# A change to a kernel

A Trainium2 kernel in raw Bass. Each change is traced through the code before it is run; then its result is given, and at the end why.

## The inputs

From the reference program:

~~~python
D_MODEL = 1024
BATCH = 1
SEQ = 512
DEPTH = 1
DEC_BATCH = 8
DEC_SEQ = 4
PAST_LEN = 4096
PAGE_SIZE = 128
D_CONV = D_MODEL // 2
D_ATTN = D_MODEL - D_CONV
HEAD_DIM = 64
N_HEADS = D_ATTN // HEAD_DIM
N_KV = 2
GQA_R = N_HEADS // N_KV
N_BR = 3
CONV_W = 3
BLK = 64
N_SEL = 16
WINDOW = 512
WIN_QB = 128
NW = WINDOW // WIN_QB
SEL_QC = 32
CMP_HID = HEAD_DIM
D_FF = ((8 * D_MODEL // 3) + 127) // 128 * 128
KV_W = 2 * N_KV * HEAD_DIM
D_IN = 3 * D_CONV + D_ATTN + 3 * KV_W + N_BR * N_HEADS
ALPHA = (2.0 * DEPTH) ** 0.25
BETA = (8.0 * DEPTH) ** -0.25
SCALE = HEAD_DIM ** -0.5
LN_EPS = 1e-5
NEG = -1e30
FORCE = 1e4
kernel_name = 'hybrid_shortconv_nsa_macaron_deepnorm_step'
_drawn_inputs = setup_inputs
def setup_inputs(seed: int = 0) -> dict:
    key = jax.random.key(seed)
    ks = iter(jax.random.split(key, 40))
    def nrm(shape, scale):
        return jax.random.normal(next(ks), shape, jnp.float32) * scale
    n_pages = PAST_LEN // PAGE_SIZE
    n_phys = (5 * DEC_BATCH * n_pages + 3) // 4
    win_rows = min(WINDOW, PAST_LEN)
    d = D_MODEL
    inp = {}
    inp['x_prompt'] = nrm((BATCH, SEQ, d), 1.0)
    inp['x_sample'] = nrm((DEC_BATCH, DEC_SEQ, d), 1.0)
    inp['cache_cmp_kv'] = nrm((DEPTH, n_phys, PAGE_SIZE, 2, N_KV, HEAD_DIM), 1.0)
    inp['cache_sel_kv'] = nrm((DEPTH, n_phys, PAGE_SIZE, 2, N_KV, HEAD_DIM), 1.0)
    inp['state_win_kv'] = nrm((DEPTH, DEC_BATCH, win_rows, 2, N_KV, HEAD_DIM), 1.0)
    inp['state_conv'] = nrm((DEPTH, DEC_BATCH, CONV_W - 1, D_CONV), 1.0)
    perm = jax.random.permutation(next(ks), n_phys)
    inp['page_table'] = perm[:DEC_BATCH * n_pages].reshape(DEC_BATCH, n_pages).astype(jnp.int32)
    inp['ffa_gate'] = nrm((DEPTH, d, D_FF), d ** -0.5)
    inp['ffa_up'] = nrm((DEPTH, d, D_FF), d ** -0.5)
    inp['ffa_down'] = nrm((DEPTH, D_FF, d), BETA * D_FF ** -0.5)
    inp['ln1_g'] = 1.0 + nrm((DEPTH, d), 0.02)
    inp['ln1_b'] = nrm((DEPTH, d), 0.02)
    inp['w_in'] = nrm((DEPTH, d, D_IN), d ** -0.5)
    inp['b_in'] = nrm((DEPTH, D_IN), 0.02)
    inp['w_conv'] = nrm((DEPTH, CONV_W, D_CONV), CONV_W ** -0.5)
    inp['cmp_w1'] = nrm((DEPTH, 2, BLK, HEAD_DIM, CMP_HID), (BLK * HEAD_DIM) ** -0.5)
    inp['cmp_w2'] = nrm((DEPTH, 2, CMP_HID, HEAD_DIM), CMP_HID ** -0.5)
    inp['cmp_pe'] = nrm((DEPTH, BLK, 2, HEAD_DIM), 0.1)
    inp['w_out'] = nrm((DEPTH, d, d), BETA * d ** -0.5)
    inp['ln2_g'] = 1.0 + nrm((DEPTH, d), 0.02)
    inp['ln2_b'] = nrm((DEPTH, d), 0.02)
    inp['ffb_gate'] = nrm((DEPTH, d, D_FF), d ** -0.5)
    inp['ffb_up'] = nrm((DEPTH, d, D_FF), d ** -0.5)
    inp['ffb_down'] = nrm((DEPTH, D_FF, d), BETA * D_FF ** -0.5)
    inp['ln3_g'] = 1.0 + nrm((DEPTH, d), 0.02)
    inp['ln3_b'] = nrm((DEPTH, d), 0.02)
    return inp
def setup_inputs(seed=0):
    import zlib
    import numpy as np
    out = dict(_drawn_inputs(seed))
    spreads = {}
    factors = {'cache_cmp_kv': 3.346,
     'cache_sel_kv': 5.694,
     'cmp_pe': 6.684,
     'ln2_g': 2.789,
     'ln2_b': 2.91,
     'ln3_g': 2.86,
     'ln3_b': 2.806}
    for name, (base, spread) in spreads.items():
        noise = np.random.default_rng([zlib.crc32(name.encode()), seed]).standard_normal(out[name].shape)
        drawn = base * np.exp(spread * noise) if base else spread * noise
        out[name] = __import__('jax').numpy.asarray(drawn.astype(out[name].dtype))
    for name, factor in factors.items():
        out[name] = (out[name] * factor).astype(out[name].dtype)
    return out
~~~

## The kernel

This version passes the check below. Parts that the changes do not touch are left out, as marked.

~~~python
from contextlib import ExitStack
import concourse.bass as bass
from concourse import mybir
F32 = mybir.dt.float32
F32R = mybir.dt.float32r
BF16 = mybir.dt.bfloat16
I32 = mybir.dt.int32
ALU = mybir.AluOpType
ACT = mybir.ActivationFunctionType
AX = mybir.AxisListType.X
DS = bass.ds
D = 1024
SEQ = 512
NB = 8
NQ = 4
NS = NB * NQ
T = SEQ + NS
HALF = T // 2
# ... lines 19 to 21 left out
FH = FT // 2
DC = 512
HD = 64
G = 2
R = 4
NH = G * R
BR = 3
BLK = 64
PAGE = 128
NPG = 32
NPHYS = 320
NBLK = NPG * 2
KVW = 256
# ... lines 35 to 48 left out
OFF_G = OFF_KV + 3 * KVW
# ... lines 50 to 53 left out
USES = {"ffa": (0, 0), "proj": (FT, FT), "out": (FT + 12, FT + 11), "ffb": (FT + 16, FT + 15)}
FILLS = {"ffa": (0, 0), "proj": (FT, FT), "out": (FT + 24, FT + 22), "ffb": (FT + 36, FT + 34)}
# ... lines 56 to 68 stand in the diff
C_REC = C_M1
C_F = 120
class Steps:
    def __init__(self, eng, sem):
        self.eng, self.sem, self.n, self.i = eng, sem, 0, None
# ... lines 74 to 77 left out
    def settle(self):
        if self.i is None:
            self.eng.wait_ge(self.sem, self.n)
        else:
            i, first, per, start = self.i
            self.eng.wait_ge(self.sem, (i - first) * per + self.n)
# ... lines 84 to 90 left out
def trunk(nc, x_prompt, x_sample, cache_cmp, cache_sel, state_win, state_conv, page_table,
# ... lines 92 to 95 left out
    with ctx:
        def sb(name, shape, dt=F32, stack=ctx):
            return stack.enter_context(nc.sbuf_tensor(name, shape, dt))
# ... lines 99 to 103 left out
        mean_w = sb("mean_w", [128, 128])
        eps = sb("eps", [128, 1])
        par = sb("par", [128, 96])
        x = sb("x", [128, KC, T])
        pages_sb = sb("pages_sb", [1, NB * NPG], I32)
# ... lines 109 to 115 stand in the diff
        new_mask = sb("new_mask", [128, 2, NS], BF16)
        qbd = sb("qbd", [128, NB, NS])
        qn = [sb(f"qn{n}", [128, NS]) for n in range(2)]
# ... lines 119 to 123 left out
        selneg = sb("selneg", [128, 2, NBLK], BF16)
# ... lines 125 to 131 left out
        w1p = sb("w1p", [128, 2, HD, HD], F32, up)
        up.close()
# ... lines 134 to 151 stand in the diff
        hl = sb("hl", [128, FH, T], F32R, ffn)
        draw = [sb(f"draw{n}", [128, FH, 128], F32, ffn) for n in range(2)]
# ... lines 154 to 207 left out
        ring = ExitStack()
        ghi = [sb(f"ghi{n}", [128, KC, 128], F32R, ring) for n in range(2)]
# ... lines 210 to 216 stand in the diff
        cb = sb("cb", [128, NB, 2, OB], F32, mid)
        pcs = sb("pcs", [128, 2, NBLK], F32, mid)
        pct = sb("pct", [64, 2, 128], F32, mid)
        imp = sb("imp", [128, 2, NBLK], F32, mid)
        rest = sb("rest", [128, 2, NBLK], F32, mid)
        gt = sb("gt", [128, 2, NBLK], F32, mid)
        eq = sb("eq", [128, 2, NBLK], F32, mid)
        pre = sb("pre", [128, 2, NBLK], F32, mid)
# ... lines 225 to 236 left out
        ps = ctx.enter_context(nc.psum_tensor("ps", [128, 8, 512], F32))
# ... lines 238 to 240 left out
        small_in_psum, par_ready = sem("small_in_psum"), sem("par_ready")
# ... lines 242 to 250 left out
        sq_ready, var_ready, std_ready = sem("sq_ready"), sem("var_ready"), sem("std_ready")
        scaled, normed, norm_hi, norm_lo = sem("scaled"), sem("normed"), sem("norm_hi"), sem("norm_lo")
        z_out = [sem("z_out0"), sem("z_out1")]
# ... lines 254 to 261 stand in the diff
                 "dma_page1_pool", "hidx_in_psum", "pads_ready", "hid_operand_ready", "hidp_in_psum", "hidp_ready",
                 "kcp_in_psum", "kcp_ready", "rep_in_psum", "vbd_ready", "spt_in_psum", "spt_by_act", "spt_by_dve",
# ... lines 264 to 272 left out
        def count_from_one(eng, sems):
            for s in sems:
                eng.sem_inc(s, ONE)
        def page_loads(eng, dst, at, first, pool, landed):
            for j in range(0, UP, 8):
                _, numbers = nc.values_load_multi_w_load_instructions(
                    pages_sb[0:1, DS(first + j, 8)], engines=[eng.engine], min_val=0, max_val=NPHYS - 1,
                    skip_runtime_bounds_check_because="the DMA itself checks its bounds")
                for k, page in enumerate(numbers):
                    eng.dma_start(dst[:, DS(at + (j + k), 1), :], pool[0, DS(page, 1)].rearrange("o p c g d -> p o (c g d)")
# ... lines 283 to 293 stand in the diff
            rows.append((R_BC, b_in[0, 0:OFF_Q].rearrange("(a b) -> a b", b=128)))
            rows.append((R_BKV, b_in[0, OFF_KV:OFF_G].rearrange("(a b) -> a b", b=128)))
            rows.append((R_WC, w_conv[0].rearrange("i (a b) -> (i a) b", b=128)))
            for row, src in rows:
                sp.dma_start(prow[row:row + src.shape[0], :], src).then_inc(dma_par, 16)
            for g in range(G):
                sp.dma_start(prow[R_BQ:R_BQ + R, g * HD:g * HD + HD],
                             b_in[0, OFF_Q + g * R * HD:OFF_Q + (g + 1) * R * HD].rearrange("(r d) -> r d", d=HD)
# ... lines 302 to 325 stand in the diff
                    with sp.Fori(0, FH) as i:
                        for s, w in enumerate((gate, up)):
                            col = sp.snap((i + half * FH) * 128)
                            free = sp.snap(i + (USES[phase][s] + half * FH + ONE))
                            sp.wait_ge(w_lo[s], free)
                            sp.dma_start(graw[s][:], w[0].rearrange("(k p) f -> p k f", p=128)[:, :, DS(col, 128)]
                                         ).then_inc(dma_w[s], 16)
                    if n == 0 and half == 0:
                        sp.wait_ge(q["kc_in_psum"], GROUPS)
                    with sp.Fori(0, KC // 2) as i:
                        for s in range(2):
                            col = sp.snap((2 * i + s) * 128)
                            free = sp.snap(i + ((2 * n + half) * (KC // 2) + ONE))
                            sp.wait_ge(d_lo[s], free)
                            sp.dma_start(draw[s][:], down_w[0, half * FH * 128:(half + 1) * FH * 128, :].rearrange(
                                "(k p) f -> p k f", p=128)[:, :, DS(col, 128)]).then_inc(dma_d[s], 16)
            ffn_loads(0, ffa_gate, ffa_up, ffa_down)
            w_in_k = w_in[0].rearrange("(k p) f -> p k f", p=128)
            for t in range(NT):
                s = t % 2
                sp.wait_ge(w_lo[s], USES["proj"][s] + t // 2 + ONE)
                for part in range(2):
# ... lines 348 to 350 left out
                    else:
                        wide = BR * NH if t == NT - 1 else 128
# ... lines 353 to 357 left out
            for c in range(2):
                for h in range(2):
                    sp.dma_start(w1p[h * BLK:(h + 1) * BLK, c, :, :], cmp_w1[0, c]).then_inc(q["dma_cmp_w"], 16)
# ... lines 361 to 366 left out
            sp.dma_start(p_conv[0, 0], ctok[NS - 2:NS, 0, :]).then_inc(q["state_stored"], 16)
# ... lines 368 to 370 left out
            for j, (prompt, sample) in enumerate(((p_cmp, s_cmp), (p_sel, s_sel), (p_win, s_win))):
# ... lines 372 to 375 left out
                if j < 2:
                    sp.dma_start(sample[0].rearrange("n q c g d -> (n q) (c g d)"),
                                 kvtok[0:NS, QT, 2 * j:2 * j + 2, :]).then_inc(stored, 16)
# ... lines 379 to 384 left out
            def sample_loads(b, i):
                sp.dma_start(win[b][:], state_win[0, DS(i * 2 + b, 1)].rearrange("o (c p) k g d -> p (o c) (k g d)", p=128)
                             ).then_inc(q[f"dma_win{b}"], 16)
                with sp.Fori(0, 2 - b) as k:
                    page_loads(sp, pages[b], k * UP, k * UP + (i * 2 + b) * NPG, cache_sel, q[f"dma_page{b}"])
# ... lines 390 to 392 left out
            sample_loads(1, 0)
            sp.wait_ge(stored, 16 * n_stored)
# ... lines 395 to 401 stand in the diff
            for t in range(KC):
                s = t % 2
# ... lines 404 to 406 left out
                cols = slice(t * 128, (t + 1) * 128)
# ... lines 408 to 414 left out
            for t in range(QT + 1):
# ... lines 416 to 419 left out
                else:
                    sp.dma_start(y_sample.rearrange("n q d -> (n q) d"), yout[0:NS, t, :]).then_inc(stored, 16)
# ... lines 422 to 425 left out
        def _(pool):
            steps = Steps(pool, pool_step)
            pool.memset(prow, 0.0).then_inc(prow_clear, 1)
            steps(pool.memset(ident[:], 0.0))
# ... lines 430 to 438 stand in the diff
            steps(pool.memset(blk_neg[:], 0.0))
            steps(pool.memset(blk_ok[:], 1.0))
# ... lines 441 to 456 left out
            def residual(n):
                for k in range(KC):
                    pool.wait_ge(norm_lo, n * KC + k + 1)
                    pool.tensor_scalar(x[:, k, :], x[:, k, :], ALPHA, None, ALU.mult).then_inc(q["residual"], 1)
# ... lines 461 to 470 left out
            def taps(cols, source):
                for tap in (2, 1, 0):
                    for t in range(4):
# ... lines 474 to 479 left out
                        if tap < 2 and t % 2:
                            steps.settle()
                            for k in range(2):
                                z = zc[:, 8 + t - 1 + k, cols][:, first:]
                                steps(pool.tensor_tensor(z, z, tap_u[k][:, cols][:, first:], ALU.add))
                            steps.settle()
                    steps.settle()
            taps(slice(0, SEQ), lambda t, tap: (zc[:, 4 + t, 0:SEQ - (2 - tap)], 2 - tap))
            pool.wait_ge(q["gates_ready"], 1)
            taps(slice(SEQ, T), lambda t, tap: (sext[:, t, :, tap:tap + NQ], 0))
# ... lines 490 to 501 stand in the diff
        @block.tensor
        def _(pe):
            count_from_one(pe, (*d_used, q["s_pv0"], q["s_pv1"], q["pv"], q["s_scores"], q["s_probs_t"]))
            def product(out, hi, lo, xhi, xlo, chunks, parts=None, last_h=None):
                last = None
                for k in range(chunks):
                    if parts is not None:
                        pe.wait_ge(norm_lo, parts + k + 1)
# ... lines 510 to 520 left out
            nc.tensor.transpose(ps[:, 7, 0:128], prow, ident[:]).then_inc(small_in_psum, 1)
            pe.wait_ge(dma_x, 32)
            for k in range(KC):
                if k == 3:
                    pe.wait_ge(par_ready, 1)
                if k >= 4:
                    pe.wait_ge((q["x_by_act"], q["x_by_dve"])[k % 2], (k - 4) // 2 + 1)
                b = 2 * (k % 4)
                for t in range(QT):
                    nc.tensor.transpose(ps[:, b, t * 128:(t + 1) * 128], xin[:, t, k * 128:(k + 1) * 128], ident[:])
                nc.tensor.transpose(ps[:, b + 1, 0:NS], xin_s[:, k * 128:(k + 1) * 128],
                                    ident[0:NS, 0:NS]).then_inc(xt_in_psum, 1)
# ... lines 533 to 558 stand in the diff
                for half in range(2):
                    before = n * FT + half * FH
                    def tile(i, parts=None):
                        for s, (done, bank) in enumerate(((sg_ready, 0), (ht_ready, 2))):
                            pe.wait_ge(w_lo[s], i + (uses[s] + half * FH + 1) + ONE)
                            if parts is None:
                                pe.wait_ge(done, i + before + ONE)
                            product(ps[:, bank:bank + 2, :], ghi[s], glo[s], xh, xl, KC, parts if s == 0 else None
# ... lines 567 to 581 left out
            def norm_products(n):
                pe.wait_ge(csum_step, (KC + 1) * (n + 1))
                for h in range(2):
                    nc.tensor.matmul(ps[:, h, 0:HALF], mean_w[:], csum[:, h * HALF:(h + 1) * HALF],
                                     start=True, stop=True).then_inc(mean_ready, 1)
                for h in range(2):
                    for k in range(KC):
                        if k % 4 == 0:
                            pe.wait_ge(sq_ready, 4 * n + 2 * h + k // 4 + 1)
# ... lines 591 to 610 stand in the diff
            compressed(GROUPS - 1)
            pe.wait_ge(q["x_lo"], KC // 2)
            pe.wait_ge(q["kc_ready"], GROUPS)
# ... lines 614 to 644 left out
            pe.wait_ge(q["qbd_ready"], 1)
# ... lines 646 to 669 left out
            pe.wait_ge(q["pcs_ready"], 1)
# ... lines 671 to 674 left out
            last.then_inc(q["imp_in_psum"], 1)
            pe.wait_ge(q["dma_cmp_w"], 16 * 8)
            pe.wait_ge(q["hid_operand_ready"], 1)
            for d in range(0, HD, 4):
                for c in range(2):
                    for h in range(2):
                        part = slice(c * 64 + h * 32, c * 64 + h * 32 + 32)
# ... lines 682 to 685 left out
            pe.wait_ge(q["pct_ready"], 1)
# ... lines 687 to 699 left out
            pe.wait_ge(q["hidp_ready"], 1)
# ... lines 701 to 708 left out
            pe.wait_ge(q["pct_ready"], 1)
# ... lines 710 to 793 left out
            def keys_t(b, i, n):
                pe.wait_ge(q[f"dma_page{b}"], (i + 1) * ((2 - b) * UP * 16))
                if b == 1:
                    pe.wait_ge(q["dma_page1_pool"], (i + 1) * (UP * 16))
# ... lines 798 to 894 left out
        def _(act):
            count_from_one(act, (sg_ready, hh_ready, q["kt_by_act"], q["s_probs"], q["s_pt_act"]))
            def split_w(s, use, fills):
                act.wait_ge(dma_w[s], fills)
                act.wait_ge(w_used[s], use)
                act.activation(ghi[s][:], graw[s][:], ACT.Copy).then_inc(w_hi[s], 1)
            def split_d(s, use):
# ... lines 902 to 915 stand in the diff
                for half in range(2):
                    before = n * FT + half * FH
                    def copy_h(j):
                        act.wait_ge(ht_ready, j + (before + 1) + ONE)
                        act.activation(hh[:, DS(j, 1), :], ht[:], ACT.Copy).then_inc(hh_ready, 1)
# ... lines 921 to 940 left out
            def norm_scale(n):
# ... lines 942 to 949 left out
                for h in range(2):
                    hs = slice(h * HALF, (h + 1) * HALF)
                    act.wait_ge(var_ready, 2 * n + h + 1)
                    act.activation(rstd[:, hs], ps[:, 2 + h, 0:HALF], ACT.Sqrt, bias=eps[:]).then_inc(std_ready, 1)
                g, b = R_LN + 16 * n, R_LN + 16 * n + 8
                affine = lambda out, part, k: act.activation(out, part, ACT.Identity, scale=par[:, g + k:g + k + 1],
                                                             bias=par[:, b + k:b + k + 1])
# ... lines 957 to 961 left out
                else:
                    for h in range(2):
                        for k in range(KC):
                            if k % 4 == 0:
# ... lines 966 to 993 stand in the diff
                        act.activation(xh[:, k:k + 2, :], x[:, k:k + 2, :], ACT.Copy).then_inc(q["x_hi"], 1)
            act.wait_ge(q["kc_in_psum"], GROUPS)
# ... lines 996 to 999 left out
            def z_result(dst, col, s, i, func=ACT.Identity):
                act.wait_ge(w_used[s], i + (USES["proj"][s] + 1))
                act.activation(dst.rearrange("p o (h t) -> p (o h) t", h=2), ps[:, 2 * s:2 * s + 2, 0:HALF], func,
                               bias=par[:, DS(col, 1)]).then_inc(z_out[s], 1)
# ... lines 1004 to 1015 left out
            for nh in range(2):
                last = act.activation(pcs[:, nh, :], ps[:, 0, nh * NBLK:(nh + 1) * NBLK], ACT.Exp,
                                      bias=small[:, C_NCM + nh:C_NCM + nh + 1],
                                      accum_out=small[:, C_CSUM + nh:C_CSUM + nh + 1])
            last.then_inc(q["ecmp_ready"], 1)
            act.wait_ge(q["maxima_ready"], 2)
            for k in range(4):
                last = act.activation(pnew[:, k, :], ps[:, 1, k * NS:(k + 1) * NS], ACT.Exp,
                                      bias=small[:, C_NNM + k:C_NNM + k + 1],
                                      accum_out=small[:, C_NSUM + k:C_NSUM + k + 1])
# ... lines 1026 to 1032 stand in the diff
            act.activation(w_cmp, w_cmp, ACT.Exp).then_inc(q["ep_ready"], 1)
            act.wait_ge(q["op_in_psum"], 1)
            act.activation(po[:], ps[:, 4:8, :], ACT.Copy).then_inc(q["op_ready"], 1)
            units = [(t, br) for t in range(QT) for br in range(2)]
            U = len(units)
            def prompt_head(r):
                act.wait_ge(q["s_pv0"], r + ONE)
                act.wait_ge(q["s_pv1"], r + ONE)
                for j in range(U + 2):
# ... lines 1042 to 1048 left out
                    if j < U:
                        t, br = units[j]
                        act.wait_ge(q["negmax"], r * U + (j + 1))
                        for g in range(G):
                            col = 2 * j + g
# ... lines 1054 to 1071 left out
            def probs_t_s(b, i, n):
                act.wait_ge(q["s_probs_t"], n + 1 + ONE)
                act.activation(pwt[:, 4:8, :].rearrange("p k t -> p (k t)"), ps[:, 6, :], ACT.Copy)
                act.activation(pwt[:, 8, :], ps[:, 7, 256:384], ACT.Copy).then_inc(q["s_pt_act"], 1)
# ... lines 1076 to 1087 left out
            act.activation(xh[:, R:KC, :], yconv[:], ACT.Copy).then_inc(q["at_hi"], 1)
            act.wait_ge(q["o_added"], R)
            act.activation(xh[:, 0:R, 0:SEQ], po[:], ACT.Copy).then_inc(q["at_hi"], 1)
# ... lines 1091 to 1105 left out
            for t in range(QT + 1):
                w = 128 if t < QT else NS
                act.wait_ge(q["y_in_psum"], t + 1)
                act.activation(yout[0:w, t, 0:512], ps[0:w, 4 + 2 * (t % 2), :], ACT.Copy).then_inc(q["y_by_act"], 1)
        @block.vector
        def _(dve):
# ... lines 1112 to 1114 left out
                dve.wait_ge(w_hi[s], use + 1)
                dve.tensor_tensor(glo[s][:], graw[s][:], ghi[s][:].bitcast(F32), ALU.subtract).then_inc(w_lo[s], 1)
# ... lines 1117 to 1123 stand in the diff
            steps(dve.tensor_reduce(small[:, F:F + 32].rearrange("p (x q) -> p x q", q=NQ), by_head, AX, ALU.add))
            dve.tensor_reduce(fold[:], ident[:].rearrange("p (c r) -> p r c", c=CH), AX, ALU.add)
            steps.settle()
            dve.tensor_copy(same[:].rearrange("p (x r q) -> p x r q", r=R, q=NQ),
                            small[:, F:F + 32].rearrange("p (x o q) -> p x o q", o=1, q=NQ).broadcast_to([128, 8, R, NQ]))
            steps(dve.tensor_reduce(small[:, 0:NQ], ident[:, 0:NS].rearrange("p (x q) -> p q x", q=NQ), AX, ALU.add))
            steps(dve.tensor_reduce(small[:, 16:32].rearrange("p (n q) -> p n q", q=NQ),
                                    ident[:].rearrange("p (n x q) -> p n q x", n=4, q=NQ), AX, ALU.add))
# ... lines 1132 to 1138 left out
            for nh in range(2):
                last = dve.tensor_scalar(new_mask[:, nh, 16 * nh:16 * nh + 16], small[:, 32:48], -1.0, -NEG,
                                         ALU.add, ALU.mult)
            last.then_inc(q["masks_ready"], 1)
            dve.wait_ge(small_in_psum, 1)
            dve.tensor_copy(par[:], ps[:, 7, 0:96]).then_inc(par_ready, 1)
            for k in range(1, KC, 2):
                dve.wait_ge(xt_in_psum, k + 1)
# ... lines 1147 to 1176 stand in the diff
                    for j in range(KC // 2):
                        part = slice(2 * j, 2 * j + 2)
                        dve.wait_ge(q["x_hi"], j + 1)
                        dve.tensor_tensor(xl[:, part, :], x[:, part, :], xh[:, part, :].bitcast(F32), ALU.subtract
                                          ).then_inc(q["x_lo"], 1)
                        dve.wait_ge(q["x_lo"], j + 1)
                        steps(dve.tensor_scalar(x[:, part, :], x[:, part, :], ALPHA, None, ALU.mult))
                    steps.settle()
            def ffn_values(n):
                uses = USES[("ffa", "ffb")[n]]
                for half in range(2):
                    before = n * FT + half * FH
                    def gated(j):
# ... lines 1190 to 1193 left out
                        dve.tensor_tensor(ht[:].rearrange("p (h t) -> p h t", h=2), ps[:, 2:4, 0:HALF],
                                          sg[:].rearrange("p (h t) -> p h t", h=2), ALU.mult).then_inc(ht_ready, 1)
# ... lines 1196 to 1235 left out
            def norm_values(n):
# ... lines 1237 to 1246 left out
                for h in range(2):
# ... lines 1248 to 1250 left out
                    if n == 2:
                        steps.settle()
                        wide = rstd[:, hs].rearrange("p (o t) -> p o t", o=1).broadcast_to([128, 4, HALF])
                        for k in range(0, KC, 4):
                            dve.tensor_tensor(x[:, k:k + 4, hs], x[:, k:k + 4, hs], wide, ALU.mult).then_inc(scaled, 1)
                if n < 2:
# ... lines 1257 to 1262 left out
                    for k in range(KC):
                        dve.tensor_tensor(x[:, k, :], x[:, k, :], rstd[:], ALU.mult).then_inc(scaled, 1)
# ... lines 1265 to 1282 left out
            for h in range(2):
                rows = slice(h * BLK, (h + 1) * BLK)
# ... lines 1285 to 1299 left out
            last.then_inc(q["qbd_ready"], 1)
            dve.wait_ge(q["ctok_in_psum"], 1)
            dve.tensor_copy(ctok[:, 0, :], ps[0:NS, 2, :])
            dve.tensor_copy(ctok[:, 1, :], ps[0:NS, 3, :]).then_inc(q["ctok_ready"], 1)
# ... lines 1304 to 1310 left out
            dve.wait_ge(q["ecmp_ready"], 1)
            steps(dve.reciprocal(small[:, C_CSUM:C_CSUM + 2], small[:, C_CSUM:C_CSUM + 2]))
            steps.settle()
            for nh in range(2):
                last = dve.tensor_scalar(pcs[:, nh, :], pcs[:, nh, :], small[:, C_CSUM + nh:C_CSUM + nh + 1], None,
                                         ALU.mult)
            last.then_inc(q["pcs_ready"], 1)
            dve.wait_ge(q["gates_in_psum"], 1)
            dve.tensor_copy(gate_s[:].rearrange("p k n -> p (k n)"), ps[:, 2, 0:BR * R * NS])
            dve.tensor_copy(sext[:, :, :, 0:2], ps[:, 3, 128:192].rearrange("p (t n i) -> p t n i", t=4, i=2))
            steps(dve.tensor_copy(gate_p[:], ps[:, 3, 0:128].rearrange("p (t k) -> p t k", t=QT)[:, :, 0:BR * NH]))
            steps.settle()
            dve.engine_nop().then_inc(q["gates_ready"], 1)
# ... lines 1324 to 1331 stand in the diff
            both = range(2)
            cand = [imp[:, nh, mid_blocks] for nh in both]
# ... lines 1334 to 1378 left out
            dve.tensor_copy(pnt[:].rearrange("p k r -> p (k r)"), ps[0:NS, 1, :]).then_inc(q["pnewt_ready"], 1)
# ... lines 1380 to 1395 left out
            wide = mx.rearrange("p (x o) -> p x o", o=1).broadcast_to([128, 32, 8])
            steps(dve.tensor_reduce(mx, by_row, AX, ALU.max)); steps.settle()
            dve.tensor_tensor(by_row, by_row, wide, ALU.subtract).then_inc(q["sp_shifted"], 1)
# ... lines 1399 to 1408 left out
            dve.tensor_tensor(by_row, by_row, wide, ALU.mult).then_inc(q["pp_ready"], 1)
# ... lines 1410 to 1421 left out
            def prompt_head(r):
# ... lines 1423 to 1445 left out
                dve.tensor_tensor(po[:, DS(r, 1), :], ps[:, 6:7, :], po[:, DS(r, 1), :], ALU.add).then_inc(q["o_added"], 1)
# ... lines 1447 to 1501 left out
            dve.tensor_scalar(cbf[:, :, OB - 1], neg_all[:], 1.0 / CH, None, ALU.mult).then_inc(q["cb_scaled"], 1)
# ... lines 1503 to 1548 left out
            dve.tensor_tensor(out_o, out_o, sum_o[:, 2], ALU.add).then_inc(q["os_ready"], 1)
# ... lines 1550 to 1552 left out
            def add_out(t):
# ... lines 1554 to 1556 left out
                dve.tensor_tensor(xt, ps[:, 2 * s:2 * s + 2, 0:HALF], xt, ALU.add).then_inc(q["out_added"], 1)
                dve.wait_ge(q["out_added"], t + 1)
                dve.wait_ge(csum_step, KC + 1 + t + 1)
                dve.tensor_tensor(csum[:], x[:, t, :], csum[:], ALU.add).then_inc(csum_step, 1)
# ... lines 1561 to 1596 left out
~~~

## The check

Each version is built for the chip and then run in the instruction-level simulator with its race detector on. The run must end, and the outputs must be finite and agree with the reference within bounds. A version can fail by a data race, a semaphore race, a deadlock, NaN or inf, wrong values, a read of memory that it has not written, or a refusal by the build. The simulator fills memory that was never written with NaN and refuses most reads of bytes that still belong to an earlier tile.

## Change 1, to the kernel above

~~~diff
--- before.py
+++ after.py
@@ -56,13 +56,15 @@
 PER_FILL = {"ffa": 1, "proj": 2, "out": 3, "ffb": 1}
 NT = ZC + ZR
 UP = NPG // 2
-PARTS = ((0, 1, 2), (3, 4, 5), (6, 7, 8), (9, 10, 11), (15, 12, 13, 14))
-FIRST = (3, 0, 3, 0, 2)
-GROUPS = len(PARTS)
+BATCHES = ((0, 1), (2, 3), (4, 5), (6,), (7,))
+FIRST = (0, 4, 0, 4, 6)
+GROUPS = len(BATCHES)
 PLACE = UP * KVW
 PLACES0 = 2 * KC * T - 2 * PLACE
-GW = 4 * 2 * UP
-SPAN = PLACES0 + 6 * PLACE + 2 * HD * 128 + 2 * 2 * G * GW
+W1_AT = PLACES0 + 8 * PLACE
+HID_AT = W1_AT + 2 * HD * HD
+HIDW = G * 2 * NBLK
+SPAN = HID_AT + 2 * HIDW
 ONE = 1
 C_NCM, C_CSUM, C_M1, C_M2, C_CNT, C_NNM, C_NSUM, C_PNM, C_PSUM = 0, 2, 4, 20, 36, 38, 42, 46, 62
 C_MX = 82
@@ -109,7 +111,7 @@
         kc_all = sb("kc_all", [128, NB, NBLK])
         vc_all = sb("vc_all", [64, NB, 128])
         w2 = sb("w2", [128, 2, HD])
-        hid_bias = sb("hid_bias", [128, 3])
+        hid_bias = sb("hid_bias", [128, 1])
         same = sb("same", [128, 128])
         fold = sb("fold", [128, NS])
         win_mask = sb("win_mask", [128, 128], BF16)
@@ -134,18 +136,15 @@
         first = ExitStack()
         span = sb("span", [128, SPAN], F32, first)
         first.close()
-        place = [span[:, PLACES0 + k * PLACE:PLACES0 + (k + 1) * PLACE] for k in range(6)]
-        cpages = [span[:, PLACES0 + at * PLACE:PLACES0 + (at + len(parts)) * PLACE].rearrange("p (a c) -> p a c", c=KVW)
-                  for at, parts in zip(FIRST, PARTS)]
-        xin = place[0].rearrange("p (t d) -> p t d", d=D)
-        w1 = span[:, PLACES0 + PLACE:PLACES0 + 3 * PLACE].rearrange("p (c d h) -> p c d h", c=2, d=HD)
-        prow = place[5][:, 0:128]
-        xin_s = place[5][0:NS, 128:128 + D]
-        at = PLACES0 + 6 * PLACE
-        wbd = span[:, at:at + 2 * HD * 2 * HD].rearrange("p (c d a h) -> p c d a h", c=2, d=HD, a=2)
-        at += 2 * HD * 2 * HD
-        hid = [span[:, at + k * 2 * G * GW:at + (k + 1) * 2 * G * GW].rearrange(
-            "p (c g u b) -> p c g u b", c=2, g=G, u=4) for k in range(2)]
+        place = [span[:, PLACES0 + k * PLACE:PLACES0 + (k + 1) * PLACE] for k in range(8)]
+        cpages = [span[:, PLACES0 + at * PLACE:PLACES0 + (at + 2 * len(batches)) * PLACE].rearrange(
+            "p (a c) -> p a c", c=KVW) for at, batches in zip(FIRST, BATCHES)]
+        xin = place[7].rearrange("p (t d) -> p t d", d=D)
+        prow = place[6][:, 0:128]
+        xin_s = place[6][0:NS, 128:128 + D]
+        w1 = span[:, W1_AT:HID_AT].rearrange("p (c d h) -> p c d h", c=2, d=HD)
+        hid = [span[:, HID_AT + k * HIDW:HID_AT + (k + 1) * HIDW].rearrange("p (g n b) -> p g n b", g=G, b=NBLK)
+               for k in range(2)]
         page0 = sb("page0", [128, 2 * KC * T])
         ffn = ExitStack()
         hh = sb("hh", [128, FH, T], F32R, ffn)
@@ -210,7 +209,6 @@
         glo = [sb(f"glo{n}", [128, KC, 128], F32R, ring) for n in range(2)]
         graw = [sb(f"graw{n}", [128, KC, 128], F32, ring) for n in range(2)]
         pe_sb = sb("pe_sb", [128, 2, HD], F32, ring)
-        pe_sum = sb("pe_sum", [128, 2, HD], F32, ring)
         ring.close()
         mid = ExitStack()
         po = sb("po", [128, R, SEQ], F32, mid)
@@ -254,8 +252,8 @@
         tok_in_psum, tok_out = sem("tok_in_psum"), sem("tok_out")
         stored = sem("stored")
         names = ("dma_first", "dma_cmp_w", "dma_cpage0", "dma_cpage1", "hid_in_psum", "hid_ready", "kc_in_psum",
-                 "kc_ready", "wbd_by_act", "wbd_by_dve", "zeros_ready", "x_by_act", "x_by_dve", "x_hi", "x_lo",
-                 "pe_summed", "bias_ready", "qbd_ready", "ecmp_ready", "pcs_ready", "imp_in_psum", "pct_ready",
+                 "kc_ready", "x_by_act", "x_by_dve", "x_hi", "x_lo",
+                 "pe_in_psum", "bias_ready", "qbd_ready", "ecmp_ready", "pcs_ready", "imp_in_psum", "pct_ready",
                  "ocs_in_psum", "ocs_ready", "sel_ready", "selt_in_psum", "selt_ready", "s_small_in_psum",
                  "maxima_ready", "pnew_ready", "pnewt_in_psum", "pnewt_ready", "onew_in_psum", "onew_ready",
                  "gates_in_psum", "gates_ready", "dma_conv", "u_ready", "conv_ready", "ctok_in_psum", "ctok_ready",
@@ -283,11 +281,18 @@
                                   ).then_inc(landed, 16)
         def group_loads(eng, g, k0, k1):
             with eng.Fori(k0, k1) as k:
-                page_loads(eng, cpages[g], k * UP, (k + (PARTS[g][k0] - k0)) * UP, cache_cmp, q[f"dma_cpage{g % 2}"])
+                page_loads(eng, cpages[g], k * UP, (k + 2 * BATCHES[g][0]) * UP, cache_cmp, q[f"dma_cpage{g % 2}"])
         @block.sync
         def _(sp):
+            sp.dma_start(pages_sb[:], page_table.rearrange("(a n) g -> a (n g)", a=1)).then_inc(q["dma_first"], 16)
             sp.dma_start(xin, x_prompt[0].rearrange("(t p) d -> p t d", p=128)).then_inc(dma_x, 16)
             sp.dma_start(xin_s, x_sample.rearrange("n q d -> (n q) d")).then_inc(dma_x, 16)
+            for h in range(2):
+                rows = slice(h * BLK, (h + 1) * BLK)
+                for c in range(2):
+                    sp.dma_start(w1[rows, c, :, :], cmp_w1[0, c]).then_inc(q["dma_cmp_w"], 16)
+                sp.dma_start(w2[rows, :, :], cmp_w2[0].rearrange("c h d -> h c d")).then_inc(q["dma_first"], 16)
+            sp.dma_start(pe_sb[0:BLK, :, :], cmp_pe[0]).then_inc(q["dma_first"], 16)
             sp.wait_ge(prow_clear, 1)
             rows = [(R_LN + 8 * n, a[0].rearrange("(a b) -> a b", b=128))
                     for n, a in enumerate((ln1_g, ln1_b, ln2_g, ln2_b, ln3_g, ln3_b))]
@@ -302,24 +307,15 @@
                              ).then_inc(dma_par, 16)
             sp.dma_start(prow[R_BG:R_BG + 1, 0:BR * NH],
                          b_in[0, OFF_G:OFF_G + BR * NH].rearrange("(a b) -> a b", a=1)).then_inc(dma_par, 16)
-            sp.dma_start(pages_sb[:], page_table.rearrange("(a n) g -> a (n g)", a=1)).then_inc(q["dma_first"], 16)
-            for h in range(2):
-                rows = slice(h * BLK, (h + 1) * BLK)
-                for c in range(2):
-                    sp.dma_start(w1[rows, c, :, :], cmp_w1[0, c]).then_inc(q["dma_cmp_w"], 16)
-                sp.dma_start(w2[rows, :, :], cmp_w2[0].rearrange("c h d -> h c d")).then_inc(q["dma_first"], 16)
-                sp.dma_start(pe_sb[rows, :, :], cmp_pe[0]).then_inc(q["dma_first"], 16)
-            sp.wait_ge(q["dma_first"], 16 * 5)
-            group_loads(sp, 0, 0, 2)
-            sp.wait_ge(q["pe_summed"], 1)
+            sp.wait_ge(q["dma_first"], 16 * 4)
+            group_loads(sp, 0, 2, 4)
+            sp.wait_ge(par_ready, 1)
             sp.wait_ge(q["x_by_act"], KC // 2)
             sp.wait_ge(q["x_by_dve"], KC // 2)
             group_loads(sp, 1, 0, 2)
             for g in range(2, GROUPS):
-                sp.wait_ge(q["hid_in_psum"], g - 1)
-                group_loads(sp, g, len(PARTS[g]) - 3, len(PARTS[g]) - 1)
-            sp.wait_ge(q["hid_in_psum"], GROUPS - 1)
-            group_loads(sp, GROUPS - 1, 0, 1)
+                sp.wait_ge(q["hid_in_psum"], min(g - 1, 2))
+                group_loads(sp, g, 0, len(BATCHES[g]))
             def ffn_loads(n, gate, up, down_w):
                 phase = ("ffa", "ffb")[n]
                 for half in range(2):
@@ -395,7 +391,7 @@
             with sp.Fori(1, NB // 2) as i:
                 for b in range(2):
                     free = sp.snap(i + ONE)
-                    sp.wait_ge(q["dma_first"], 16 * 5)
+                    sp.wait_ge(q["dma_first"], 16 * 4)
                     sp.wait_ge(q[f"s_pv{b}"], free)
                     sample_loads(b, i)
             w_o = w_out[0]
@@ -430,9 +426,6 @@
             steps(pool.memset(causal[:], 0.0))
             pool.memset(mean_w[:], 1.0 / D).then_inc(const_ready, 1)
             pool.memset(eps[:], EPS).then_inc(const_ready, 1)
-            pool.memset(wbd[:, 1], 0.0).then_inc(q["zeros_ready"], 1)
-            for tile in hid:
-                pool.memset(tile, 0.0).then_inc(q["zeros_ready"], 1)
             for tile in (qbd, win_mask):
                 pool.memset(tile[:], 0.0)
             pool.memset(new_mask[:], NEG)
@@ -490,12 +483,12 @@
             pool.tensor_tensor(yconv[:], zc[:, 0:4, :], zc[:, 8:12, :], ALU.mult).then_inc(q["conv_ready"], 1)
             pool.wait_ge(q["hidp_in_psum"], 1)
             pool.memset(qs[:], 0.0).then_inc(q["pads_ready"], 1)
-            pool.wait_ge(q["dma_first"], 16 * 5)
+            pool.wait_ge(q["dma_first"], 16 * 4)
             pool.wait_ge(q["conv_ready"], 1)
             page_loads(pool, pages[1], UP, NPG + UP, cache_sel, q["dma_page1_pool"])
             with pool.Fori(1, NB // 2) as i:
                 free = pool.snap(i + ONE)
-                pool.wait_ge(q["dma_first"], 16 * 5)
+                pool.wait_ge(q["dma_first"], 16 * 4)
                 pool.wait_ge(q["s_pv1"], free)
                 page_loads(pool, pages[1], UP, i * (2 * NPG) + (NPG + UP), cache_sel, q["dma_page1_pool"])
             residual(1)
@@ -533,26 +526,28 @@
             def hidden_cached(g):
                 if g >= 2:
                     pe.wait_ge(q["hid_ready"], g - 1)
-                pe.wait_ge(q[f"dma_cpage{g % 2}"], sum(len(PARTS[k]) for k in range(g % 2, g + 1, 2)) * UP * 16)
+                wide = len(BATCHES[g]) * NPG * G
+                pe.wait_ge(q[f"dma_cpage{g % 2}"], sum(len(BATCHES[k]) for k in range(g % 2, g + 1, 2)) * NPG * 16)
                 for d in range(HD):
-                    for c in range(2):
-                        col = c * 128 + d
+                    for h, c in ((0, 0), (1, 1), (0, 1), (1, 0)):
+                        rows, col = slice(h * BLK, (h + 1) * BLK), c * 128 + d
                         last = nc.tensor.matmul(
-                            ps[:, 2 * (g % 2) + c, 0:len(PARTS[g]) * UP * G], wbd[:, c, d, :, :].rearrange("p a h -> p (a h)"),
-                            cpages[g][:, :, col:col + HD + 1:HD], start=(d == 0), stop=(d == HD - 1))
+                            ps[c * HD:(c + 1) * HD, 2 * (g % 2) + h, 0:wide], w1[rows, c, d, :],
+                            cpages[g][rows, :, col:col + HD + 1:HD].rearrange("p a g -> p g a"),
+                            start=(d == 0), stop=(d == HD - 1))
                 last.then_inc(q["hid_in_psum"], 1)
             def compressed(p):
                 pe.wait_ge(q["hid_ready"], p + 1)
                 if p >= 2:
                     pe.wait_ge(q["kc_ready"], p - 1)
+                many = len(BATCHES[p])
                 for g in range(G):
-                    nc.tensor.matmul(ps[g * HD:(g + 1) * HD, 4 + p % 2, 0:32 * len(PARTS[p])], w2[:, 0, :],
-                                     hid[p % 2][:, 0, g, 0:len(PARTS[p]), :].rearrange("p u b -> p (u b)"), start=True, stop=True)
-                for k, part in enumerate(PARTS[p]):
-                    rows = slice(part % 2 * 32, part % 2 * 32 + 32)
+                    nc.tensor.matmul(ps[g * HD:(g + 1) * HD, 4 + p % 2, 0:NBLK * many], w2[0:HD, 0, :],
+                                     hid[p % 2][0:HD, g, 0:many, :].rearrange("p n b -> p (n b)"), start=True, stop=True)
+                for k in range(many):
                     for g in range(G):
-                        last = nc.tensor.matmul(ps[rows, 6 + p % 2, k * 128 + g * HD:k * 128 + (g + 1) * HD],
-                                                hid[p % 2][:, 1, g, k, :], w2[:, 1, :], start=True, stop=True)
+                        last = nc.tensor.matmul(ps[0:NBLK, 6 + p % 2, k * 128 + g * HD:k * 128 + (g + 1) * HD],
+                                                hid[p % 2][HD:128, g, k, :], w2[HD:128, 1, :], start=True, stop=True)
                 last.then_inc(q["kc_in_psum"], 1)
             def ffn_products(n):
                 uses = USES[("ffa", "ffb")[n]]
@@ -591,20 +586,16 @@
                         last = nc.tensor.matmul(ps[:, 2 + h, 0:HALF], mean_w[:], sq[:, k, h * HALF:(h + 1) * HALF],
                                                 start=(k == 0), stop=(k == KC - 1))
                     last.then_inc(var_ready, 1)
-            pe.wait_ge(q["dma_first"], 16 * 5)
+            pe.wait_ge(q["dma_first"], 16 * 4)
+            pe.wait_ge(q["dma_cmp_w"], 16 * 4)
             pe.wait_ge(q["x_by_act"], KC // 2)
             pe.wait_ge(q["x_by_dve"], KC // 2)
-            pe.wait_ge(q["pe_summed"], 1)
-            for c in range(2):
-                for h in range(2):
-                    rows = slice(h * HD, (h + 1) * HD)
-                    last = nc.tensor.matmul(ps[rows, 7, c:c + 1], pe_sum[rows, c, :], mean_w[rows, 0:1],
-                                            start=True, stop=True)
-            last.then_inc(small_in_psum, 1)
-            pe.wait_ge(q["wbd_by_act"], 1)
-            pe.wait_ge(q["wbd_by_dve"], 1)
+            for d in range(HD):
+                for c in range(2):
+                    last = nc.tensor.matmul(ps[c * HD:(c + 1) * HD, 7, 0:1], w1[0:BLK, c, d, :], pe_sb[0:BLK, c, d:d + 1],
+                                            start=(d == 0), stop=(d == HD - 1))
+            last.then_inc(q["pe_in_psum"], 1)
             hidden_cached(0)
-            pe.wait_ge(q["bias_ready"], 1)
             for g in range(1, GROUPS):
                 hidden_cached(g)
                 compressed(g - 1)
@@ -902,14 +893,13 @@
                 act.wait_ge(dma_d[s], use * 16 + 16)
                 act.wait_ge(d_used[s], use + ONE)
                 act.activation(dhi[s][:], draw[s][:], ACT.Copy).then_inc(d_hi[s], 1)
+            act.wait_ge(q["dma_first"], 16 * 4)
+            group_loads(act, 0, 0, 2)
             for k in range(0, KC, 2):
                 act.wait_ge(xt_in_psum, k + 1)
                 b = 2 * (k % 4)
                 act.activation(x[:, k, 0:SEQ], ps[:, b, :], ACT.Copy)
                 act.activation(x[:, k, SEQ:T], ps[:, b + 1, 0:NS], ACT.Copy).then_inc(q["x_by_act"], 1)
-            act.wait_ge(q["dma_cmp_w"], 16 * 4)
-            act.wait_ge(q["zeros_ready"], 4)
-            act.activation(wbd[BLK:128, :, :, 1, :], w1[BLK:128], ACT.Copy).then_inc(q["wbd_by_act"], 1)
             def ffn_gates(n):
                 phase = ("ffa", "ffb")[n]
                 uses, fills = USES[phase], FILLS[phase]
@@ -966,28 +956,25 @@
                                 act.wait_ge(scaled, KC * n + 2 * h + k // 4 + 1)
                             part = x[:, k, h * HALF:(h + 1) * HALF]
                             affine(part, part, k).then_inc(normed, 1)
-            act.wait_ge(q["dma_first"], 16 * 5)
+            act.wait_ge(par_ready, 1)
             act.wait_ge(q["x_by_act"], KC // 2)
             act.wait_ge(q["x_by_dve"], KC // 2)
-            group_loads(act, 0, 2, 3)
-            act.wait_ge(q["pe_summed"], 1)
-            group_loads(act, 1, 2, 3)
+            group_loads(act, 1, 2, 4)
             act.wait_ge(q["bias_ready"], 1)
             for p in range(GROUPS):
                 act.wait_ge(q["hid_in_psum"], p + 1)
                 if p >= 2:
                     act.wait_ge(q["kc_in_psum"], p - 1)
-                for c in range(2):
-                    for h in range(2):
-                        rows = slice(h * HD, (h + 1) * HD)
-                        for g in range(G):
-                            last = act.activation(
-                                hid[p % 2][rows, c, g, 0:len(PARTS[p]), h * UP:(h + 1) * UP],
-                                ps[rows, 2 * (p % 2) + c, 0:32 * len(PARTS[p])].rearrange("p (u a g) -> p g u a", a=UP, g=G)[:, g],
-                                ACT.Silu, bias=hid_bias[rows, c:c + 1])
+                many = len(BATCHES[p])
+                for h in range(2):
+                    last = act.activation(
+                        hid[p % 2].rearrange("p g n (a h) -> p g n a h", h=2)[:, :, 0:many, :, h],
+                        ps[:, 2 * (p % 2) + h, 0:many * NPG * G].rearrange("p (g n a) -> p g n a", g=G, a=NPG),
+                        ACT.Silu, bias=hid_bias[:])
                 last.then_inc(q["hid_ready"], 1)
-                if p + 2 < GROUPS:
-                    group_loads(act, p + 2, len(PARTS[p + 2]) - 1, len(PARTS[p + 2]))
+                for g in range(2, GROUPS):
+                    if min(g - 1, 2) == p + 1:
+                        group_loads(act, g, len(BATCHES[g]), 2 * len(BATCHES[g]))
                 if p == GROUPS - 2:
                     act.wait_ge(q["x_by_dve"], KC // 2)
                     for k in range(0, KC, 2):
@@ -1026,7 +1013,7 @@
             last.then_inc(q["pnew_ready"], 1)
             act.wait_ge(q["hidp_in_psum"], 1)
             act.activation(hidp[:].rearrange("p h a g -> p (h a g)"), ps[:, 7, 0:2 * QT * G], ACT.Silu,
-                           bias=hid_bias[:, 2:3]).then_inc(q["hidp_ready"], 1)
+                           bias=hid_bias[:]).then_inc(q["hidp_ready"], 1)
             act.wait_ge(q["spt_in_psum"], 1)
             act.activation(spt[:, 0, :], ps[:, 2, :], ACT.Copy).then_inc(q["spt_by_act"], 1)
             act.wait_ge(q["sp_shifted"], 1)
@@ -1117,7 +1104,6 @@
             def split_d(s, use):
                 dve.wait_ge(d_hi[s], use + 1)
                 dve.tensor_tensor(dlo[s][:], draw[s][:], dhi[s][:].bitcast(F32), ALU.subtract).then_inc(d_lo[s], 1)
-            dve.memset(wbd[:, 0], 0.0).then_inc(q["zeros_ready"], 1)
             dve.wait_ge(const_ready, 6)
             F = C_F
             by_head = ident[:].rearrange("p (x r q) -> p x q r", r=R, q=NQ)
@@ -1147,30 +1133,14 @@
                 b = 2 * (k % 4)
                 dve.tensor_copy(x[:, k, 0:SEQ], ps[:, b, :])
                 dve.tensor_copy(x[:, k, SEQ:T], ps[:, b + 1, 0:NS]).then_inc(q["x_by_dve"], 1)
-            dve.wait_ge(q["dma_cmp_w"], 16 * 4)
-            dve.wait_ge(q["zeros_ready"], 4)
-            dve.tensor_copy(wbd[0:BLK, :, :, 0, :], w1[0:BLK]).then_inc(q["wbd_by_dve"], 1)
-            dve.wait_ge(q["dma_first"], 16 * 5)
-            dve.wait_ge(q["wbd_by_dve"], 1)
-            dve.wait_ge(q["wbd_by_act"], 1)
-            steps(dve.tensor_tensor(w1, w1, pe_sb[:].rearrange("p c (d o) -> p c d o", o=1).broadcast_to(
-                [128, 2, HD, HD]), ALU.mult)); steps.settle()
-            for c in range(2):
-                last = dve.tensor_reduce(pe_sum[:, c, :], w1[:, c].rearrange("p d h -> p h d"), AX, ALU.add)
-            last.then_inc(q["pe_summed"], 1)
-            dve.wait_ge(small_in_psum, 2)
-            dve.tensor_scalar(hid_bias[:, 0:2], ps[:, 7, 0:2], float(D), None, ALU.mult)
-            dve.tensor_scalar(hid_bias[0:HD, 2:3], ps[0:HD, 7, 0:1], float(D), None, ALU.mult)
-            dve.tensor_scalar(hid_bias[HD:128, 2:3], ps[HD:128, 7, 1:2], float(D), None, ALU.mult
-                              ).then_inc(q["bias_ready"], 1)
+            dve.wait_ge(q["pe_in_psum"], 1)
+            dve.tensor_copy(hid_bias[:], ps[:, 7, 0:1]).then_inc(q["bias_ready"], 1)
             for p in range(GROUPS):
                 dve.wait_ge(q["kc_in_psum"], p + 1)
-                for k, n in enumerate(PARTS[p]):
-                    n, part = divmod(n, 2)
-                    rows = slice(part * 32, part * 32 + 32)
-                    dve.tensor_copy(kc_all[:, n, rows], ps[:, 4 + p % 2, k * 32:(k + 1) * 32])
-                    last = dve.tensor_copy(vc_all[rows, n, :], ps[rows, 6 + p % 2, k * 128:(k + 1) * 128])
-                last.then_inc(q["kc_ready"], 1)
+                n, many = BATCHES[p][0], len(BATCHES[p])
+                dve.tensor_copy(kc_all[:, n:n + many, :].rearrange("p n b -> p (n b)"), ps[:, 4 + p % 2, 0:many * NBLK])
+                dve.tensor_copy(vc_all[:, n:n + many, :].rearrange("p n d -> p (n d)"),
+                                ps[0:NBLK, 6 + p % 2, 0:many * 128]).then_inc(q["kc_ready"], 1)
                 if p == GROUPS - 3:
                     dve.wait_ge(q["x_by_act"], KC // 2)
                     dve.wait_ge(q["x_by_dve"], KC // 2)
@@ -1324,8 +1294,7 @@
             dve.wait_ge(q["imp_in_psum"], 1)
             dve.tensor_copy(pct[:].rearrange("p n r -> p (n r)"), ps[0:NBLK, 5, 0:256]).then_inc(q["pct_ready"], 1)
             for nh in range(2):
-                steps(dve.tensor_copy(imp[:, nh, :].rearrange("p (j a h) -> p j h a", j=2, h=2),
-                                      ps[:, 4, nh * NBLK:(nh + 1) * NBLK].rearrange("p (j h a) -> p j h a", j=2, h=2)))
+                steps(dve.tensor_copy(imp[:, nh, :], ps[:, 4, nh * NBLK:(nh + 1) * NBLK]))
             steps.settle()
             mid_blocks = slice(1, NBLK - 1)
             picks = N_SEL - 3
~~~

### Trace

1. The hunks in order.
 - Constants: PARTS (15 halves) becomes BATCHES, FIRST=(0,4,0,4,6), eight places, W1_AT, HID_AT, HIDW, SPAN.
 - hid_bias is [128,1]; wbd and pe_sum are gone; place, cpages, xin, prow, xin_s, w1 and hid are re-aliased in span.
 - Semaphores: wbd_by_*, zeros_ready and pe_summed go; pe_in_psum arrives.
 - sync: loads reordered, dma_first total 4, group loads re-split with ACT.
 - pool: memsets of wbd and hid removed; waits become 16*4.
 - PE: hidden_cached, compressed and the bias product rewritten. ACT: group loads moved, Silu rewritten. DVE: wbd, pe_sum and bias code replaced, kc/vc copies rewritten, imp no longer permuted.

2. Space. PLACE = 16*256 = 4096 floats; T=544, KC=8, so 2*KC*T = 8704 and PLACES0 = 8704-8192 = 512. Old SPAN: 512 + 24576 + 16384 + 4*GW*2, with GW=128 giving 2*2*2*128 = 1024; total 42496. New: W1_AT = 512+32768 = 33280; HID_AT = 33280+8192 = 41472; HIDW = 2*2*64 = 256; SPAN = 41984. It shrinks by 512 floats, so no growth.

3. Group counts. BATCHES lengths are 2,2,2,1,1, needing 4,4,4,2,2 places. Groups 0 and 2 use places 0-3, groups 1 and 3 start at 4 (group 3: 4-5), group 4: 6-7. page_loads issues UP=16 pages of one [128,256] page each per k, page number column k*16 + batch*32. Group 0, k=0..3 covers columns 0..63, two batches. Group 4: k=0,1 gives 224..255. The last column is inside 256.

4. DMA counts for PE. Group 0 waits dma_cpage0 at 2*32*16 = 1024; sync loads k 2..3 and ACT k 0..1, 64 DMAs of 16 = 1024. Group 2: 128*16; sync range 0..2, ACT range 2..4. Group 4: +32, sync 0..1, ACT 1..2. Group 1: 64; group 3: 64+32 = 96, sync 0..1, ACT 1..2. All match. Could group 2's increments fill group 0's wait? Group 2 starts after hid_in_psum 1, which follows PE's wait on group 0. Group 4 starts at hid_in_psum min(3,2)=2, while group 2's wait (128*16) is on the same dma_cpage0: group 4 can start before group 2 lands. hid_in_psum>=2 means PE finished groups 0 and 1; group 2's DMAs can still be in flight. Sync, having issued group 2 after hid_in_psum>=1, waits for 2, then issues group 3 and group 4. Group 4 increments dma_cpage0 with 32 DMAs, while PE waits for 2048 there.

5. Is that closed? Total on dma_cpage0 after groups 0, 2 and 4 is 1024+1024+512 = 2560. PE's wait for group 2 at 2048 can be met by 1024 of group 0, 512 of group 4 and only half of group 2. Nothing printed holds group 4 until group 2 landed: sync has only `sp.wait_ge(q["hid_in_psum"], min(g - 1, 2))`, which for g=4 is 2, not 3. On ACT, `if min(g - 1, 2) == p + 1` issues group 2 at p=0 and groups 3 and 4 at p=1, after hid_in_psum>=2, with the same lack.

6. Old code for comparison: there the wait for g was hid_in_psum g-1; group 4 waited 3, so group 2 was consumed first. The Trainium skill's DMA page states that two DMAs in flight sharing one semaphore can let the wait pass before the first has landed, and that completion is not FIFO per issuing engine. So PE's `pe.wait_ge(q["dma_cpage0"], 2048)` can be met by different increments, and the matmul read of places 0-3 is then not ordered after the DMA writes. With the group 3 load on dma_cpage1 the same question: group 1 was consumed at hid_in_psum 2, so that one is closed.

7. Memory of the early group 4. Places 6-7 were last used by group 1 (places 4-7), read by PE before hid_in_psum 2, so the overwrite itself is ordered. Group 3 into 4-5 likewise. The early issue is deliberate for space; only the shared count is open.

8. Startup aliasing. xin is place 7, prow and xin_s place 6. Group 1's loads wait par_ready (after the prow transpose) and x_by_act, x_by_dve at 4 (after all xt transposes) on both sync and ACT. Pool's prow memset precedes prow_clear. xin_s shares place 6 from column 128 (128+1024 < 4096), disjoint from prow. ACT reaches its group 1 loads after norm code definitions only. Group 0 occupies 0-3 with no earlier tenant. Closed.

9. Does ACT's early `group_loads(act, 0, 0, 2)` block anything? It waits dma_first 64: pages_sb, two w2, pe_sb = 4 increments, issued by sync before the prow_clear wait. pages_sb is covered by that full count. No cycle.

10. Bias product. out `ps[c*64:(c+1)*64, 7, 0:1]`, lhsT w1[0:64,c,d,:] (K=64, M=64), rhs pe_sb[0:64,c,d:d+1]. For c=0 and c=1 the accumulation groups interleave in bank 7 but on different quadrants (0-63, 64-127), so the start flags stay separate. PE waits dma_cmp_w 64 (four increments by sync) and dma_first. Later PE waits dma_cmp_w 16*8, four more from w1p, unchanged. The bank 7 read of par by DVE precedes x_by_dve, which PE waits. DVE writes hid_bias [128,1]; halves are k then v.

11. hidden_cached. Order (0,0),(1,1),(0,1),(1,0): output partitions by c, bank 2*(g%2)+h, width 2*32*2 = 128. Row group h differs; each bank holds only one row half h, so two row tiles never share a bank. Quadrants by c keep start flags apart. For g=0 banks 0,1 and g=1 banks 2,3: xt in banks 0-7 drained by x_by_*. Bank 4-7 in compressed: k at 4+p%2, v at 6+p%2. compressed(1) writes bank 7 after hid_ready 2, which follows bias_ready on ACT, so the DVE bias read is done.

12. compressed row tiles: k uses rows 0-63, v uses rows 64-127, in separate banks 4/5 and 6/7. Silu writes hid as `(a h)` giving block 2a+h, natural order; DVE copies it contiguously into kc_all, and imp's permutation is dropped in step with it. Dim counts: output [128,2,many,32], input the same.

13. Reuse of hid: ACT p>=2 waits kc_in_psum p-1. hid_in_psum banks reused at g>=2 wait hid_ready g-1. Closed. The hid memset is no longer needed as every block is written. PE order: hidden 1, compressed 0, hidden 2: no cycle.

14. Forecast. Layout, counts and PSUM placement hold. The open item is group 4's increments joining dma_cpage0 while PE's wait for 2048 is pending. Both engines issue it on hid_in_psum 2 alone, so a wait that different increments can meet exists on every schedule; the race detector would report the semaphore before a data mismatch arises. The fault is expected as a semaphore race, with a data race on places 0-3 as the alternative label.

Verdict before the run: it fails with a semaphore race (chance of passing: 8 in 100).

### Result

The version failed with a semaphore race.

~~~text
SemaphoreRace: Activation (I-8033) increments semaphore 148:dma_cpage0 from 2048 to 2064 and is not ordered after PE (I-3466)'s wait for it >= 2048, which can be met by Activation (I-7632) (incremented it to 1040), SP (I-708) (incremented it to 1056), Activation (I-7647) (incremented it to 1072), SP (I-723) (incremented it to 1088), Activation (I-7662) (incremented it to 1104), SP (I-738) (incremented it to 1120), Activation (I-7677) (incremented it to 1136), SP (I-753) (incremented it to 1152), Activation (I-7692) (incremented it to 1168), SP (I-768) (incremented it to 1184), Activation (I-7707) (incremented it to 1200), SP (I-783) (incremented it to 1216), Activation (I-7722) (incremented it to 1232), SP (I-798) (incremented it to 1248), Activation (I-7737) (incremented it to 1264), SP (I-813) (incremented it to 1280), Activation (I-7775) (incremented it to 1296), Activation (I-7790) (
~~~

## Why change 1 failed

Another version passed the same check. Against the failing version:

~~~diff
--- before.py
+++ after.py
@@ -58,6 +58,7 @@
 UP = NPG // 2
 BATCHES = ((0, 1), (2, 3), (4, 5), (6,), (7,))
 FIRST = (0, 4, 0, 4, 6)
+LANDED = ("dma_cpage0", "dma_cpage1", "dma_cpage0", "dma_cpage1", "dma_cpage2")
 GROUPS = len(BATCHES)
 PLACE = UP * KVW
 PLACES0 = 2 * KC * T - 2 * PLACE
@@ -251,7 +252,7 @@
         z_out = [sem("z_out0"), sem("z_out1")]
         tok_in_psum, tok_out = sem("tok_in_psum"), sem("tok_out")
         stored = sem("stored")
-        names = ("dma_first", "dma_cmp_w", "dma_cpage0", "dma_cpage1", "hid_in_psum", "hid_ready", "kc_in_psum",
+        names = ("dma_first", "dma_cmp_w", "dma_cpage0", "dma_cpage1", "dma_cpage2", "hid_in_psum", "hid_ready", "kc_in_psum",
                  "kc_ready", "x_by_act", "x_by_dve", "x_hi", "x_lo",
                  "pe_in_psum", "bias_ready", "qbd_ready", "ecmp_ready", "pcs_ready", "imp_in_psum", "pct_ready",
                  "ocs_in_psum", "ocs_ready", "sel_ready", "selt_in_psum", "selt_ready", "s_small_in_psum",
@@ -281,7 +282,7 @@
                                   ).then_inc(landed, 16)
         def group_loads(eng, g, k0, k1):
             with eng.Fori(k0, k1) as k:
-                page_loads(eng, cpages[g], k * UP, (k + 2 * BATCHES[g][0]) * UP, cache_cmp, q[f"dma_cpage{g % 2}"])
+                page_loads(eng, cpages[g], k * UP, (k + 2 * BATCHES[g][0]) * UP, cache_cmp, q[LANDED[g]])
         @block.sync
         def _(sp):
             sp.dma_start(pages_sb[:], page_table.rearrange("(a n) g -> a (n g)", a=1)).then_inc(q["dma_first"], 16)
@@ -527,7 +528,7 @@
                 if g >= 2:
                     pe.wait_ge(q["hid_ready"], g - 1)
                 wide = len(BATCHES[g]) * NPG * G
-                pe.wait_ge(q[f"dma_cpage{g % 2}"], sum(len(BATCHES[k]) for k in range(g % 2, g + 1, 2)) * NPG * 16)
+                pe.wait_ge(q[LANDED[g]], sum(len(BATCHES[k]) for k in range(g + 1) if LANDED[k] == LANDED[g]) * NPG * 16)
                 for d in range(HD):
                     for h, c in ((0, 0), (1, 1), (0, 1), (1, 0)):
                         rows, col = slice(h * BLK, (h + 1) * BLK), c * 128 + d
~~~

Group 4's loads share `dma_cpage0` with groups 0 and 2. In the failing version `sp.wait_ge(q["hid_in_psum"], min(g - 1, 2))` releases group 4 at 2, and ACT's `if min(g - 1, 2) == p + 1` issues groups 3 and 4 together at p = 1. A value of 2 shows only that groups 0 and 1 were consumed; group 2 may still be in flight.

PE's wait for group 2 is (2+2)*32*16 = 2048. Groups 0 and 2 supply 1024 each and group 4 adds 512, so 1024 + 512 + 512 can meet it with half of group 2 missing. The increment from 2048 to 2064 by I-8033 exceeds groups 0 and 2 together, so it is likely group 4's. The message names the missing order after the wait; an increment that a wait did not count but that could fill its count races when it is ordered neither after that wait nor after the increments that the wait counted, and group 4's have neither order.

The first working kernel issued group 4 after `hid_in_psum` 3 on both queues, behind that wait. The repair gives group 4 `dma_cpage2` through `LANDED`, in the names, in `group_loads` and in PE's wait, which becomes 512. This cures it: 2048 then needs all of group 2, and the early issue stays.

The Trainium skill's DMA page reports stale data on trn2 when in-flight DMAs share a semaphore, so the result on a chip can be wrong too; this version was not run there.

The trace in hindsight. The forecast was right. Steps 4 and 5 decided it: 1024, 2048 and 2560 recount, and so does the half-missing group 2. Step 6 rightly named the older wait of 3 as the protection.

Step 1 is false in "15 halves": the old PARTS hold 3+3+3+3+4 = 16. Step 8 is false in "after norm code definitions only": ACT also runs its four trips of `for k in range(0, KC, 2)` copies and group 0's loads first; the closing waits stand. Step 7's "deliberate for space" is a guess.

The passing version, with bias product, banks, Silu and aliasing unchanged, settles those doubts for the simulator. The alternative data race was not reported.

To carry over. When a change lets a later DMA group start earlier, check whether an earlier group's counted wait on the same semaphore is still pending, and recompute whether the later increments could fill it.
